# A change to a kernel

A Trainium2 kernel in raw Bass for eight cores. Each change is traced through the code before it is run; then its result is given, and at the end why.

## The inputs

From the reference program:

~~~python
D_MODEL = 1024
BATCH = 8
SEQ = 2048
DEPTH = 2
DEC_BATCH = 128
DEC_SEQ = 4
PAST_LEN = 16384
HEAD_DIM = 64
N_HEADS = D_MODEL // 128
N_KV_HEADS = 2
Q_GROUP = N_HEADS // N_KV_HEADS
WINDOW = 128
ATTN_WIDTH = N_HEADS * HEAD_DIM
KV_WIDTH = N_KV_HEADS * HEAD_DIM
SSM_WIDTH = D_MODEL // 2
GROUP_CH = 16
SSM_GROUPS = SSM_WIDTH // GROUP_CH
SSM_STATE = 64
D_FF = 4 * D_MODEL
IN_COLS = ATTN_WIDTH + 2 * KV_WIDTH + SSM_WIDTH + 2 * D_MODEL
EPS = 1e-6
DT_MIN = 0.001
DT_MAX = 0.1
NEG_INF = -1e30
def setup_inputs(seed: int = 0) -> dict:
    key = jax.random.key(seed)
    ks = jax.random.split(key, 32)
    f32 = jnp.float32
    nrm = lambda k, shape, s: jax.random.normal(k, shape, f32) * s
    rows = min(WINDOW, PAST_LEN)
    L, G, P, GC = DEPTH, SSM_GROUPS, SSM_STATE, GROUP_CH
    n_idx = jnp.arange(P, dtype=f32)
    return {
        'x_prompt': nrm(ks[0], (BATCH, SEQ, D_MODEL), 1.0),
        'x_sample': nrm(ks[1], (DEC_BATCH, DEC_SEQ, D_MODEL), 1.0),
        'cache_k': nrm(ks[2], (L, DEC_BATCH, rows, N_KV_HEADS, HEAD_DIM), 1.0),
        'cache_v': nrm(ks[3], (L, DEC_BATCH, rows, N_KV_HEADS, HEAD_DIM), 1.0),
        'state_ssm_re': nrm(ks[4], (L, DEC_BATCH, G, P), 0.5),
        'state_ssm_im': nrm(ks[5], (L, DEC_BATCH, G, P), 0.5),
        'norm1_g': 1.0 + nrm(ks[6], (L, D_MODEL), 0.02),
        'w_in': nrm(ks[7], (L, D_MODEL, IN_COLS), D_MODEL ** -0.5),
        'b_gate': nrm(ks[8], (L, 2 * D_MODEL), 0.01),
        'q_norm_g': 1.0 + nrm(ks[9], (L, HEAD_DIM), 0.02),
        'k_norm_g': 1.0 + nrm(ks[10], (L, HEAD_DIM), 0.02),
        'attn_sinks': nrm(ks[11], (L, N_HEADS), 0.5),
        'lam_re': -0.5 + nrm(ks[12], (L, G, P), 0.01),
        'lam_im': math.pi * n_idx + nrm(ks[13], (L, G, P), 0.01),
        'log_step': jax.random.uniform(ks[14], (L, G), f32, math.log(DT_MIN), math.log(DT_MAX)),
        'b_re': nrm(ks[15], (L, G, P, GC), (2 * GC) ** -0.5),
        'b_im': nrm(ks[16], (L, G, P, GC), (2 * GC) ** -0.5),
        'c_re': nrm(ks[17], (L, G, GC, P), P ** -0.5),
        'c_im': nrm(ks[18], (L, G, GC, P), P ** -0.5),
        'd_skip': nrm(ks[19], (L, SSM_WIDTH), 1.0),
        'w_glu': nrm(ks[20], (L, SSM_WIDTH, SSM_WIDTH), SSM_WIDTH ** -0.5),
        'b_glu': nrm(ks[21], (L, SSM_WIDTH), 0.01),
        'w_attn_o': nrm(ks[22], (L, ATTN_WIDTH, D_MODEL), ATTN_WIDTH ** -0.5),
        'w_ssm_o': nrm(ks[23], (L, SSM_WIDTH, D_MODEL), SSM_WIDTH ** -0.5),
        'w_out': nrm(ks[24], (L, D_MODEL, D_MODEL), D_MODEL ** -0.5),
        'norm2_g': 1.0 + nrm(ks[25], (L, D_MODEL), 0.02),
        'w_up': nrm(ks[26], (L, D_MODEL, D_FF), D_MODEL ** -0.5),
        'w_down': nrm(ks[27], (L, D_FF, D_MODEL), D_FF ** -0.5),
    }
~~~

## The kernel

This version passes the check below. Parts that the changes do not touch are left out, as marked.

~~~python
# ... lines 1 to 3 stand in the diff
import concourse.bass as bass
import concourse.mybir as mybir
from concourse.bass_utils import run_bass_kernel_spmd
F32 = mybir.dt.float32
BF16 = mybir.dt.bfloat16
I32 = mybir.dt.int32
AF = mybir.ActivationFunctionType
ALU = mybir.AluOpType
NCORES = 8
# ... lines 13 to 16 left out
L = 2
# ... lines 18 to 23 left out
P_G1, P_G2, P_BG, P_QKG, P_ESK, P_ESX, P_DSK, P_BGL, P_END = 0, 16, 32, 64, 68, 76, 84, 116, 124
# ... lines 25 to 30 left out
A_OFF = {}
# ... lines 32 to 38 left out
    def up(self, name, n=1):
        self.v[name] = self.v.get(name, 0) + n
        return self.v[name]
    def at(self, name):
        return self.v.get(name, 0)
# ... lines 44 to 47 left out
    def wait_ge(self, sem, value):
        if value > self.had.get(id(sem), 0):
            self.had[id(sem)] = value
            self.engine.wait_ge(sem, value)
def bc_mid(ap2, n):
    return ap2.unsqueeze(1).to_broadcast([ap2.shape[0], n, ap2.shape[1]])
def bc_last(ap2, n):
    return ap2.unsqueeze(2).to_broadcast([ap2.shape[0], ap2.shape[1], n])
def subs_of(b):
    return [(0, 512)] if b < 3 else [(0, 256), (256, 320)]
def width_of(b):
    return 512 if b < 3 else 576
FSUBS = [(0, 0, 512), (1, 512, 512), (2, 1024, 512), (3, 1536, 288), (3, 1824, 288)]
FUNITS = [(c, s) for c in range(8) for s in range(5)]
# ... lines 62 to 64 left out
def chunk_of(kind, i):
    if kind in ("ga", "gs", "out", "u", "q"):
        return kind + str(i // 2)
# ... lines 68 to 81 stand in the diff
        units = qk_units(b)
        for x, unit in enumerate(units):
# ... lines 84 to 103 left out
        yield from tiles(b, "so", range(4))
        for i in range(4, 8):
# ... lines 106 to 117 stand in the diff
            for m in range(8):
                yield ("dn", x - 1, m)
def make_plan():
    num, loads, last = {}, [], []
    count = 0
    for l in range(L):
        mine = {}
        def use(key, load):
            if key not in mine:
                mine[key] = len(loads)
# ... lines 128 to 134 stand in the diff
            if name is not None:
                use((b, name), ("a", l, b, name) + CHUNK[name])
# ... lines 137 to 143 stand in the diff
            if kind != "n2":
                c = FUNITS[x][0]
# ... lines 146 to 148 left out
NUM, LOADS, LAST = make_plan()
# ... lines 150 to 164 left out
        for kind, idx in (("gs", range(4)), ("glu", range(4)), ("so", range(4))):
# ... lines 166 to 177 left out
def sum_banks(blk):
    return ([6], [7], [5], [5, 4])[blk]
def build_program():
    nc = bass.Bass("TRN2", target_bir_lowering=False)
    def din(name, shape, dt=F32):
        return nc.dram_tensor(name, list(shape), dt, kind="ExternalInput").ap()
    def dout(name, shape, dt=F32):
        return nc.dram_tensor(name, list(shape), dt, kind="ExternalOutput").ap()
# ... lines 186 to 193 left out
    tab_p = din("tab_p", [L, 128, 48])
    tab_b = din("tab_b", [L, 128, 1024])
    tab_c = din("tab_c", [L, 128, 1024])
# ... lines 197 to 212 left out
    with stack:
# ... lines 214 to 217 left out
        PSUM = stack.enter_context(nc.psum_tensor("PS", [128, 8, 512], F32))
        X = sb("X", [128, 8, NT])
        WR = [sb("wr%d" % i, [128, 2048], BF16) for i in range(RING)]
        BM = sb("BM", [128, 2, 16, 128], BF16)
        CM = sb("CM", [128, 2, 16, 128], BF16)
        TM = sb("TM", [128, 16, 128], BF16)
# ... lines 224 to 227 left out
        ident = sb("ident", [128, 128])
# ... lines 229 to 232 left out
        MAGT = sb("MAGT", [128, 16, 128])
        H = sb("H", [128, 2, 8, 130], BF16)
        HM = sb("HM", [128, 2, 16])
# ... lines 236 to 238 left out
        TS = sb("TS", [128, 26, 16])
        TKI = sb("TKI", [128, 32], I32)
        XNS = [sb("XN%d" % i, [128, 8, 512 + 64 * i], BF16) for i in range(2)]
        SQ = [sb("SQ%d" % i, [128, 576], BF16) for i in range(2)]
        RS = sb("RS", [128, 576])
        def scope(prefix, shapes):
            st = ExitStack()
            out = {}
            for name, (shape, dt) in shapes.items():
                out[name] = st.enter_context(nc.sbuf_tensor(prefix + name, list(shape), dt))
            return st, out
# ... lines 250 to 253 left out
        sc2, A2 = scope("a_", dict(
            GA=([128, 8, 576], BF16), PT=([128, 2, 1152], BF16), Xc0=([128, 2, 512], BF16), Xc1=([128, 2, 512], BF16),
# ... lines 256 to 267 stand in the diff
        GA, PT, Ma, Mb = (A2[k] for k in ("GA", "PT", "Ma", "Mb"))
# ... lines 269 to 287 left out
# ... lines 288 to 296 stand in the diff
# ... lines 297 to 301 left out
        x0_in = [sem("x0_in%d" % i) for i in range(4)]
        tabx_in = sem("tabx_in")
        eb_made = sem("eb_made")
        blk_in = sem("blk_in")
        x_in = [sem("x_in%d" % i) for i in range(4)]
        tab_in = sem("tab_in")
        tab_step = sem("tab_step")
        tab_act = sem("tab_act")
        ph_step = sem("ph_step")
        bx_turned = sem("bx_turned")
        bm_out = sem("bm_out")
        k_lag = sem("k_lag")
        set_up = sem("set_up")
        pool_up = sem("pool_up")
        w_in = [sem("w_in%d" % i) for i in range(RING)]
        mm_done = sem("mm_done")
# ... lines 318 to 374 left out
        relu_done = sem("relu_done")
        hf_done = sem("hf_done")
        acc_done = sem("acc_done")
# ... lines 378 to 381 left out
        def fence(e, n):
            e.drain().then_inc(fence_in, 1)
            e.wait_ge(fence_in, FENCED * n.up("fence"))
# ... lines 385 to 388 left out
        tab_mark = {}
        def sp_program(sp):
# ... lines 391 to 398 left out
            for i in range(4):
                sp.wait_ge(x0_in[i], 16)
            def keep(names):
                for name in names:
                    li = sorted(KEPT)[n.up("kept") - 1]
# ... lines 404 to 409 stand in the diff
                    w.wait_ge(yg_in, n.at("yg_in"))
                    w.wait_ge(yg_in2, n.at("yg_in"))
                for i in range(2):
                    for d in range(4):
                        sp.dma_start(out=UP[32 * d:32 * d + 32, i::4, 0:128],
                                     in_=u_home(b)[32 * i:32 * i + 32, :, 128 * d:128 * d + 128]).then_inc(up_in, 16)
                        if b == 3:
# ... lines 417 to 434 stand in the diff
# ... lines 435 to 462 left out
                    if b == 3:
                        w.wait_ge(hs_step, 8 * (l + 1))
                        sp.dma_start(out=hs[l], in_=HS_flat).then_inc(hs_out, 16)
                        w.wait_ge(hc_step, tab_mark["hc", l])
                        sp.dma_start(out=hp[l].rearrange("p (c s) -> p c s", c=2), in_=HC[:, :, :]).then_inc(hp_out, 16)
# ... lines 468 to 477 stand in the diff
# ... lines 478 to 485 left out
        def pe_program(pe):
            n, w = Count(), Waiter(pe)
            occ = {}
            def claim(bank):
                if bank in occ:
                    w.wait_ge(*occ[bank])
# ... lines 492 to 501 left out
            def square_sums(piece, subs, banks):
                w.wait_ge(sq_done, n.up("sq"))
                for bank, (o, wd) in zip(banks, subs):
                    if piece == 0:
                        claim(bank)
                    mm = pe.matmul(PSUM[:, bank, 0:wd], lhsT=oned[:, :], rhs=SQ[piece % 2][:, o:o + wd], start=(piece == 0), stop=(piece == 7))
                mm.then_inc(mm_done, 1)
                n.up("mm")
# ... lines 510 to 534 stand in the diff
                    w.wait_ge(up_in2, n.at("up"))
                claim(6)
                claim(7)
                for i in range(4):
                    s = 4 * gi + i
                    pe.matmul(PSUM[:, 6, i * 128:(i + 1) * 128], lhsT=BM[:, 0, s, :], rhs=UP[:, s, 0:128], start=True, stop=True)
                    mm = pe.matmul(PSUM[:, 7, i * 128:(i + 1) * 128], lhsT=BM[:, 1, s, :], rhs=UP[:, s, 0:128], start=True, stop=True)
                mm.then_inc(x_done, 1)
                occ[6] = occ[7] = (xev_done, n.up("xev"))
# ... lines 544 to 586 left out
            def values(h):
                hp_ = h % 2
# ... lines 589 to 594 stand in the diff
                    pe.matmul(out[:, 128 * t:128 * t + 256], lhsT=VTO[:, 1 + t, hp_, :], rhs=Pt[:, t, :], start=(t == 0), stop=False)
                pe.matmul(out[:, 384:512], lhsT=VTO[:, 4, hp_, :], rhs=Pt[:, 3, 0:128], start=False, stop=False)
                pe.matmul(out[:, 0:128], lhsT=VTO[:, 0, hp_, :], rhs=Pt[:, 3, 128:256], start=False, stop=True).then_inc(pv_done, 1)
# ... lines 598 to 644 left out
            def block(l, b):
                subs, ns, units = subs_of(b), len(subs_of(b)), qk_units(b)
                XN = XNS[b % 2]
# ... lines 648 to 657 left out
                for x, (kind, i, si) in enumerate(units):
# ... lines 659 to 666 left out
                    if x:
# ... lines 668 to 673 stand in the diff
                    for k in range(8):
                        mm = pe.matmul(PSUM[:, bank, t * 128:(t + 1) * 128], lhsT=XN[:, k, 128 * t:128 * t + 128], rhs=Wkv[:, k, 128:256],
                                       start=(k == 0), stop=(k == 7))
                mm.then_inc(mm_done, 1)
                n.up("mm")
                occ[bank] = (v_out, n.up("v"))
                if b == 3:
                    bank = UNIT_BANKS[(len(units) + 1) % 4]
                    claim(bank)
# ... lines 683 to 690 stand in the diff
# ... lines 691 to 778 left out
            def ffn(l):
# ... lines 780 to 787 left out
                for x in range(len(FUNITS) + 1):
                    if x < len(FUNITS):
# ... lines 790 to 793 left out
                        if c == 0 and s < 4:
# ... lines 795 to 803 stand in the diff
                        c, s = FUNITS[x - 1]
                        blk, o, wd = FSUBS[s]
                        if s == 0:
                            W["dn", c] = [weights(4), weights(4)]
# ... lines 808 to 822 stand in the diff
                    square_sums(piece, subs_of(1), sum_banks(1))
                for b in range(4):
                    block(l, b)
# ... lines 826 to 834 stand in the diff
                return act.activation(out=out, in_=in_, func=AF.Copy)
            def sq_piece(number, blk, piece):
                c0, wd = 512 * blk, width_of(blk)
                w.wait_ge(mm_done, n.at("sums%d" % (piece % 2)))
                act.activation(out=SQ[piece % 2][:, 0:wd], in_=X[:, piece, c0:c0 + wd], func=AF.Square).then_inc(sq_done, 1)
                n.v["sums%d" % (piece % 2)] = number
            def rs(num7, subs, banks):
                w.wait_ge(mm_done, num7)
                w.wait_ge(xn_done, 8 * n.at("norms"))
                for bank, (o, wd) in zip(banks, subs):
                    act.activation(out=RS[:, o:o + wd], in_=PSUM[:, bank, 0:wd], func=AF.Ln, bias=EPS).then_inc(rs_ln, 1)
                for si, (o, wd) in enumerate(subs):
                    w.wait_ge(rs_ln, n.up("rs_ln"))
                    act.activation(out=RS[:, o:o + wd], in_=RS[:, o:o + wd], func=AF.Exp, scale=-0.5).then_inc(rs_done, 1)
                n.up("norms")
            def tables_first(l):
                w.wait_ge(tab_in, 16 * (l + 1))
                act.activation(out=TS[:, 2, :], in_=TS[:, 2, :], func=AF.Exp).then_inc(tab_act, 1)
            def tables_trig(l):
                w.wait_ge(tab_step, tab_mark["T1", l])
# ... lines 855 to 866 stand in the diff
                        w.wait_ge(mm_done, NUM[l, b, "u", i, si])
# ... lines 868 to 873 left out
            def states(g, gi):
                w.wait_ge(x_done, n.up("x"))
                if gi >= 2:
                    w.wait_ge(h_done, 4 * g + gi - 1)
                elif g > 0:
                    w.wait_ge(h_done, 4 * g)
                copy(Xc[gi % 2][:, :, :], PSUM[:, 6:8, :]).then_inc(xev_done, 1)
            def block(l, b):
# ... lines 882 to 904 left out
                for x in range(len(units)):
                    square(x)
                    if x:
# ... lines 908 to 913 stand in the diff
# ... lines 914 to 917 left out
                if b == 3:
                    if l > 0:
                        w.wait_ge(vf_out, 32 * l)
                    copy(VF[:, 0:128], vv[:, 3, :]).then_inc(vf_done, 1)
                copy(VTO[:, 1:5, 1, 64:128], vv[:, :, 64:128]).then_inc(v_out, 1)
                if b == 3:
                    vb = UNIT_BANKS[(len(units) + 1) % 4]
                    w.wait_ge(mm_done, num("vs", 0))
# ... lines 926 to 933 stand in the diff
# ... lines 934 to 1028 left out
            def ffn(l):
# ... lines 1030 to 1034 left out
                for x, (c, s) in enumerate(FUNITS):
# ... lines 1036 to 1038 left out
                    for j in range(4):
                        i = n.up("up")
# ... lines 1041 to 1047 stand in the diff
            act.wait_ge(par_in, 32)
            act.activation(out=par[:, P_ESK:P_DSK], in_=par[:, P_ESK:P_DSK], func=AF.Exp).then_inc(eb_made, 1)
            act.wait_ge(bias_in, 32)
# ... lines 1051 to 1071 stand in the diff
                    act.wait_ge(biasp_in, 16)
                    act.activation(out=EB[:, :, :].rearrange("p h c -> p (h c)"), in_=BIASP, func=AF.Exp).then_inc(eb_made, 1)
                    w.wait_ge(eb_made, 4)
                for b in range(4):
                    if l == 0 and b < 2:
                        w.wait_ge(x_in[b + 2], 16)
# ... lines 1078 to 1085 stand in the diff
                return dve.tensor_tensor(out=out, in0=a, in1=b, op=o)
            def stt(out, a, s, b, o0, o1):
                return dve.scalar_tensor_tensor(out=out, in0=a, scalar=s, in1=b, op0=o0, op1=o1)
            def norm(dst, blk, gcol, tiles=range(8)):
                c0, wd = 512 * blk, width_of(blk)
                if tiles[0] == 0:
                    w.wait_ge(rs_done, n.up("rs", len(subs_of(blk))))
                for k in tiles:
                    stt(dst(k), X[:, k, c0:c0 + wd], par[:, gcol + k:gcol + k + 1], RS[:, 0:wd], ALU.mult, ALU.mult).then_inc(xn_done, 1)
            def then(inst, mark=None):
                x = n.up("tab")
                inst.then_inc(tab_step, 1)
                if mark is not None:
                    tab_mark[mark] = x
                dve.wait_ge(tab_step, x)
# ... lines 1101 to 1104 left out
            def C_(out, a, mark=None):
                then(dve.tensor_copy(out=out, in_=a), mark)
# ... lines 1107 to 1115 left out
            def tables_angles(l):
# ... lines 1117 to 1125 left out
                S_(M1, ANG, math.pi, ALU.is_gt)
# ... lines 1127 to 1132 stand in the diff
                T_(T2_, SN, CS, ALU.mult)
# ... lines 1134 to 1160 left out
                T_(T1_, AP[1, 1], LR, ALU.mult)
# ... lines 1162 to 1189 stand in the diff
                    Ar, Ai = bc_last(AP[0, k], 32), bc_last(AP[1, k], 32)
# ... lines 1191 to 1201 stand in the diff
                for d0 in range(4):
                    for k in range(4 - d0):
                        d1 = d0 + k
# ... lines 1205 to 1210 stand in the diff
                j = n.up("qk")
# ... lines 1212 to 1342 left out
            def step(l, b, gi, m=1):
                if (l, b, gi) not in run:
                    run[l, b, gi] = ssm_pieces(4 * l + b, gi)
                for _ in range(m):
                    next(run[l, b, gi], None)
            def block(l, b):
                g = 4 * l + b
# ... lines 1350 to 1360 stand in the diff
                    for x in range(len(units)):
# ... lines 1362 to 1478 left out
            def ffn(l):
                def norm2(blk):
# ... lines 1481 to 1486 stand in the diff
                    blk, o, wd = FSUBS[s]
                    if c == 0 and s < 2:
                        norm2(s + 2)
                    for m in range(8):
                        i = n.up("dn")
                        w.wait_ge(mm_done, NUM[l, 9, "dn", x, m])
                        xv = X[:, m, o:o + wd]
# ... lines 1494 to 1499 stand in the diff
            dve.wait_ge(par_in, 32)
            for l in range(L):
                c = P_QKG + 2 * l
# ... lines 1503 to 1523 stand in the diff
                while n.at("load") < min(upto, len(LOADS)):
# ... lines 1525 to 1556 left out
            def phases(l):
                P4c, P4s = TS[:, 24, :], TS[:, 25, :]
                def then(inst):
                    x = n.up("ph")
                    inst.then_inc(ph_step, 1)
                    pool.wait_ge(ph_step, x)
                def T_(out, a, b, o):
                    then(pool.tensor_tensor(out=out, in0=a, in1=b, op=o))
                w.wait_ge(tab_step, tab_mark["P4", l])
                then(pool.tensor_copy(out=PHc32[:, :, 0], in_=P4c))
                then(pool.tensor_copy(out=PHs32[:, :, 0], in_=P4s))
                m = 1
                while m < 128:
                    for lo in range(0, m, 32):
                        k = min(32, m - lo)
# ... lines 1572 to 1589 stand in the diff
# ... lines 1590 to 1624 left out
            def ffn(l):
                base = PLACE["up", l, 0, 0]
                load(base + 6)
                for x, (c, s) in enumerate(FUNITS):
                    blk, o, wd = FSUBS[s]
                    if x >= 2:
                        w.wait_ge(mm_done, NUM[l, 9, "dn", x - 2, 7])
                    for j in range(4):
                        i = n.up("up")
# ... lines 1634 to 1639 stand in the diff
                        load(base + 4 * (c - 1) + 10)
                    if l < L - 1 and 8 <= x < 8 + len(A_CHUNKS):
                        name, k, cols = A_CHUNKS[x - 8]
                        part = slice(A_OFF[name], A_OFF[name] + k * cols)
                        pool.dma_start(out=wab[l + 1][:, part], in_=wa[l + 1][:, part]).then_inc(wab_cast, 16)
# ... lines 1645 to 1663 stand in the diff
# ... lines 1664 to 1672 left out
    ident = np.eye(128, dtype=np.float32)
    blk = np.zeros((128, 128), np.float32)
# ... lines 1675 to 1703 left out
    return dict(c_ident=ident, c_blk64=blk, c_biasp=biasp.reshape(128, 2048), c_biasc=biasc, c_biasnf=biasnf)
# ... lines 1705 to 1716 left out
        part = dict(u=m[:, 768:1280], kv=m[:, 512:768], q=m[:, 0:512][:, qperm], ga=m[:, 1280:2304], gs=m[:, 2304:3328],
                    ao=w_ao[l][qperm], glu=w_glu[l], so=w_so[l], out=w_out[l])
# ... lines 1719 to 1743 left out
    sp = lambda a: a.reshape(16, 128).T
    tab_p = np.zeros((L, 128, 48), np.float32)
    tab_b = np.zeros((L, 128, 2, 16, 2, 16), np.float32)
    tab_c = np.zeros((L, 128, 2, 16, 2, 16), np.float32)
# ... lines 1748 to 1762 left out
    states = [f(inp['state_ssm_re']).reshape(L, 128, 16, 128), f(inp['state_ssm_im']).reshape(L, 128, 16, 128)]
# ... lines 1764 to 1805 left out
~~~

## The check

Each version is built for the chip and then run in the instruction-level simulator with its race detector on. The run must end, and the outputs must be finite and agree with the reference within bounds. A version can fail by a data race, a semaphore race, a deadlock, NaN or inf, wrong values, a read of memory that it has not written, or a refusal by the build. The simulator fills memory that was never written with NaN and refuses most reads of bytes that still belong to an earlier tile.

## Change 1, to the kernel above

~~~diff
--- before.py
+++ after.py
@@ -1,3 +1,4 @@
+import itertools
 import math
 import numpy as np
 from contextlib import ExitStack
@@ -68,14 +69,15 @@
     if kind in ("ao", "so"):
         return kind + str(i // 4)
     return {"k": "kv", "v": "kv", "vs": "kv", "glu": "glu"}.get(kind)
-def mixing_items():
+def mixing_items(l):
     def tiles(b, kind, idx):
         for i in idx:
             for si in range(len(subs_of(b))):
                 yield (b, kind, i, si)
     for b in (0, 1):
-        for piece in range(8):
-            yield (b, "ss", piece, 0)
+        if b == 1 or l == 0:
+            for piece in range(8):
+                yield (b, "ss", piece, 0)
         if b == 0:
             yield from tiles(0, "u", range(4))
     for b in range(4):
@@ -106,12 +108,15 @@
             yield from tiles(b, "gs", [i])
             yield from tiles(b, "so", [i])
     yield from tiles(3, "out", range(8))
-def ffn_items():
+NEXT_SUMS = (37, 38)
+def ffn_items(l):
     yield ("n2", 0, 0)
     for x in range(len(FUNITS) + 1):
         if x < len(FUNITS):
             for j in range(4):
                 yield ("up", x, j)
+                if l < L - 1 and x in NEXT_SUMS:
+                    yield ("ss", 4 * (x - NEXT_SUMS[0]) + j, 0)
             if x < 3:
                 yield ("n2", x + 1, 0)
         if x >= 1:
@@ -128,7 +133,7 @@
                 loads.append(load)
                 last.append(0)
             last[mine[key]] = count
-        for b, kind, i, si in mixing_items():
+        for b, kind, i, si in mixing_items(l):
             count += 1
             num[l, b, kind, i, si] = count
             name = chunk_of(kind, i)
@@ -137,7 +142,11 @@
             if kind == "sav":
                 use((b, "ck"), ("cache", l, 0, "ck", 1, 2048))
                 use((b, "cv"), ("cache", l, 1, "cv", 1, 2048))
-        for kind, x, j in ffn_items():
+        for kind, x, j in ffn_items(l):
+            if kind == "ss":
+                count += 1
+                num[l + 1, 0, "ss", x, 0] = count
+                continue
             for piece in range(8 if kind == "n2" else 1):
                 count += 1
                 num[l, 9, kind, x, piece if kind == "n2" else j] = count
@@ -256,12 +265,12 @@
             Ma=([128, 2, 512], BF16), Mb=([128, 2, 512], BF16), Y10=([128, 512], BF16), Y11=([128, 512], BF16),
             T10=([128, 512], BF16), T11=([128, 512], BF16)))
         sc2.close()
-        sc2, TB = scope("t_", dict(BX=([128, 2, 16, 128], F32), Bi=([128, 2, 512], F32), Ci=([128, 2, 512], F32)))
+        sc2, TB = scope("t_", dict(BX0=([128, 16, 128], F32), BX1=([128, 16, 128], F32), Bi=([128, 2, 512], F32), Ci=([128, 2, 512], F32)))
         sc2.close()
         sc.close()
         sc, B = scope("b_", dict(
             XN2=([128, 8, 1600], BF16), H0=([128, 4, 512], BF16), H1=([128, 4, 512], BF16), R0=([128, 512], BF16),
-            R1=([128, 512], BF16)))
+            R1=([128, 512], BF16), BX0=([128, 16, 128], F32), Bi=([128, 2, 512], F32)))
         sc.close()
         UY, R2, KT, VTO, VS, UP = (A1[k] for k in ("UY", "R2", "KT", "VTO", "VS", "UP"))
         RSq = [A1["RSq0"], A1["RSq1"]]
@@ -288,9 +297,16 @@
         SA, SBt = ma_f[:, 0:256], ma_f[:, 256:512]
         PHc32 = CM[:, :, :, :].rearrange("p a s j -> p (a s j)").bitcast(F32).rearrange("p (s j) -> p s j", s=16)
         PHs32 = xn_flat[1][:, 0:4096].bitcast(F32).rearrange("p (s j) -> p s j", s=16)
-        PQ = UP[:, :, :].rearrange("p s j -> p (s j)")[:, 0:2048].bitcast(F32).rearrange("p (t s j) -> p t s j", t=2, s=16)
         r2_flat = R2[:, :, :].rearrange("p a b -> p (a b)")
-        TQ1, TQ2 = r2_flat[:, 0:1024].bitcast(F32), r2_flat[:, 1024:2048].bitcast(F32)
+        up_flat = UP[:, :, :].rearrange("p s j -> p (s j)").bitcast(F32)
+        h_flat = H[:, :, :, :].rearrange("p a s j -> p (a s j)").bitcast(F32)
+        bm_flat = BM[:, :, :, :].rearrange("p a s j -> p (a s j)").bitcast(F32)
+        PQ = [f[:, 0:1024].rearrange("p (t s j) -> p t s j", t=2, s=16) for f in (up_flat, h_flat)]
+        TQ1 = [r2_flat[:, 0:1024].bitcast(F32), bm_flat[:, 0:512]]
+        TQ2 = [r2_flat[:, 1024:2048].bitcast(F32), bm_flat[:, 512:1024]]
+        CI_IN = [TB["Ci"], bm_flat[:, 1024:2048].rearrange("p (c n) -> p c n", c=2)]
+        BI_IN = [TB["Bi"], B["Bi"]]
+        BXS = [[TB["BX0"], TB["BX1"]], [B["BX0"], MAGT]]
         def u_home(b):
             return UY if b == 0 else R2
         BIASP = MAGT[:, :, :].rearrange("p s j -> p (s j)")
@@ -404,6 +420,9 @@
                     assert LOADS[li][3] == name
                     w.wait_ge(w_in[li % RING], 16 * (li // RING + 1))
                     sp.dma_start(out=wab[0][:, A_OFF[name]:A_OFF[name] + 2048], in_=WR[li % RING][:, :]).then_inc(wab_out[li % RING], 16)
+            def table_inputs(l):
+                sp.dma_start(out=BI_IN[l][:, :, :], in_=tab_b[l].rearrange("p (c n) -> p c n", c=2)).then_inc(tabx_in, 16)
+                sp.dma_start(out=CI_IN[l][:, :, :], in_=tab_c[l].rearrange("p (c n) -> p c n", c=2)).then_inc(tabx_in, 16)
             def turn_u(b):
                 w.wait_ge(u_out, n.up("u", 4 * len(subs_of(b))))
                 if b > 0:
@@ -417,18 +436,16 @@
                             sp.dma_start(out=UP[32 * d:32 * d + 32, i::4, 128:144],
                                          in_=u_home(b)[32 * i:32 * i + 32, :, 512 + 16 * d:528 + 16 * d]).then_inc(up_in, 16)
             for l in range(L):
-                if l > 0:
-                    sp.dma_start(out=TS[:, 0:3, :], in_=tab_p[l].rearrange("p (a s) -> p a s", a=3)).then_inc(tab_in, 16)
-                sp.dma_start(out=TB["Bi"][:], in_=tab_b[l].rearrange("p (c n) -> p c n", c=2)).then_inc(tabx_in, 16)
-                sp.dma_start(out=TB["Ci"][:], in_=tab_c[l].rearrange("p (c n) -> p c n", c=2)).then_inc(tabx_in, 16)
                 if l == 0:
+                    table_inputs(0)
                     for b in range(1, 4):
                         c0, wd = b * 512, width_of(b)
                         sp.dma_start(out=X[:, :, c0:c0 + wd], in_=xt[:, :, c0:c0 + wd]).then_inc(x_in[b], 16)
                         if b == 1:
                             sp.dma_start(out=BIASP, in_=c_biasp[:, :]).then_inc(biasp_in, 16)
                     keep(("u0", "u1", "kv", "q0", "q1"))
-                w.wait_ge(ph_step, tab_mark["ph", l])
+                if l == 0:
+                    w.wait_ge(ph_step, tab_mark["ph", l])
                 turn_u(0)
                 for b in range(4):
                     g = 4 * l + b
@@ -468,10 +485,11 @@
                         w.wait_ge(hs_out, 16 * (l + 1))
                         w.wait_ge(hp_out, 16 * (l + 1))
                 fence(sp, n)
+                if l < L - 1:
+                    sp.dma_start(out=TS[:, 0:3, :], in_=tab_p[l + 1].rearrange("p (a s) -> p a s", a=3)).then_inc(tab_in, 16)
+                    table_inputs(l + 1)
                 sp.dma_start(out=kso[l], in_=cache_k[l][:, 4:128, :]).then_inc(shift_out, 16)
                 sp.dma_start(out=vso[l], in_=cache_v[l][:, 4:128, :]).then_inc(shift_out, 16)
-                if l < L - 1:
-                    fence(sp, n)
             for s, (blk, o, wd) in enumerate(FSUBS):
                 sp.wait_ge(acc_done, 8 * (len(FUNITS) * L - 5 + s + 1))
                 sp.dma_start(out=yt[:, :, o:o + wd], in_=X[:, :, o:o + wd]).then_inc(y_out, 16)
@@ -510,25 +528,25 @@
                 if piece == 7:
                     for bank in banks[:len(subs)]:
                         occ[bank] = (rs_ln, n.up("rs_ln"))
-            def tables(l):
-                BX, Ci = TB["BX"], TB["Ci"]
+            def turn_bx(l, c, gi):
                 w.wait_ge(tab_step, tab_mark["BX", l])
-                for c in range(2):
-                    for gi in range(4):
-                        bank = 7 - (4 * c + gi) % 2
-                        claim(bank)
-                        for i in range(4):
-                            tr = pe.transpose(out=PSUM[:, bank, i * 128:(i + 1) * 128], in_=BX[:, c, 4 * gi + i, :], identity=ident[:, :])
-                        tr.then_inc(bx_turned, 1)
-                        occ[bank] = (bm_out, n.up("bm"))
+                bank = 7 - (4 * c + gi) % 2
+                claim(bank)
+                for i in range(4):
+                    tr = pe.transpose(out=PSUM[:, bank, i * 128:(i + 1) * 128], in_=BXS[l][c][:, 4 * gi + i, :], identity=ident[:, :])
+                tr.then_inc(bx_turned, 1)
+                occ[bank] = (bm_out, n.up("bm"))
+            def lag_table(l, part):
                 w.wait_ge(tab_step, tab_mark["nCi", l])
-                claim(7)
-                for s in range(16):
+                if part == 0:
+                    claim(7)
+                for s in range(8 * part, 8 * part + 8):
                     for c in range(2):
-                        mm = pe.matmul(PSUM[:, 7, 32 * s:32 * s + 32], lhsT=BX[:, c, s, :], rhs=Ci[:, c, 32 * s:32 * s + 32],
+                        mm = pe.matmul(PSUM[:, 7, 32 * s:32 * s + 32], lhsT=BXS[l][c][:, s, :], rhs=CI_IN[l][:, c, 32 * s:32 * s + 32],
                                        start=(c == 0), stop=(c == 1))
-                mm.then_inc(k_lag, 1)
-                occ[7] = (tab_step, tab_mark["TM", l])
+                if part == 1:
+                    mm.then_inc(k_lag, 1)
+                    occ[7] = (tab_step, tab_mark["TM", l])
             def ssm_x(b, gi):
                 if gi == 0:
                     w.wait_ge(up_in, n.up("up", 128 * (2 if b == 3 else 1)))
@@ -589,6 +607,7 @@
                 bank = 4 + hp_
                 w.wait_ge(eb_done, n.up("eb"))
                 w.wait_ge(v_out, n.at("v"))
+                w.wait_ge(pool_up, 2 * (n.at("blk") // 4 + 1))
                 claim(bank)
                 out, Pt = PSUM[:, bank, :], PT[:, hp_, 0:1024].rearrange("p (t c) -> p t c", t=4)
                 for t in (0, 2, 1):
@@ -668,6 +687,8 @@
                         stat(x - 1)
                     if x == 1 and b > 0:
                         ssm_x(b, 1)
+                    if b == 0 and l > 0 and x in (1, 4):
+                        ssm_x(b, x // 4)
                 bank = UNIT_BANKS[len(units) % 4]
                 claim(bank)
                 for t in range(4):
@@ -683,8 +704,12 @@
                     group(PSUM[0:64, bank, 0:128], [(XN[:, k, 512:576], Wkv[:, k, 128:256]) for k in range(8)])
                     occ[bank] = (v_out, n.up("v"))
                 stat(len(units) - 1)
-                if b == 0:
-                    tables(l)
+                if b == 0 and l == 0:
+                    for c in range(2):
+                        for gi in range(4):
+                            turn_bx(l, c, gi)
+                    lag_table(l, 0)
+                    lag_table(l, 1)
                     ssm_x(b, 0)
                     ssm_x(b, 1)
                 Wo = None
@@ -795,9 +820,11 @@
                             w.wait_ge(xn_done, 8 * n.up("norms"))
                         for j in range(4):
                             i = n.up("up_mm")
-                            if i > 3:
-                                w.wait_ge(relu_done, i - 3)
+                            claim(i % 3)
                             group(PSUM[:, i % 3, 0:wd], [(cols(W["up", c][j // 2], j, k, 2), x2(blk, k, o, wd)) for k in range(8)])
+                            occ[i % 3] = (relu_done, i)
+                            if l < L - 1 and x in NEXT_SUMS:
+                                square_sums(4 * (x - NEXT_SUMS[0]) + j, subs_of(0), sum_banks(0))
                         if c == 0 and s < 3:
                             norm2(s + 1)
                     if x >= 1:
@@ -808,15 +835,21 @@
                         w.wait_ge(hf_done, 4 * n.up("hf"))
                         for m in range(8):
                             i = n.up("dn_mm")
-                            if i > 3:
-                                w.wait_ge(acc_done, i - 3)
+                            claim(3 + i % 3)
                             group(PSUM[:, 3 + i % 3, 0:wd], [(cols(W["dn", c][m // 4], m, j, 4), Hf[(x - 1) % 2][:, j, 0:wd]) for j in range(4)])
+                            occ[3 + i % 3] = (acc_done, i)
+                    if l < L - 1 and x in (25, 26):
+                        lag_table(l + 1, x - 25)
+                    if l < L - 1 and 29 <= x < 33:
+                        for k in range(2 * (x - 29), 2 * (x - 29) + 2):
+                            turn_bx(l + 1, k // 4, k % 4)
             w.wait_ge(set_up, 3)
             w.wait_ge(blk_in, 16)
             w.wait_ge(par_in, 32)
             for l in range(L):
-                for piece in range(8):
-                    square_sums(piece, subs_of(0), sum_banks(0))
+                if l == 0:
+                    for piece in range(8):
+                        square_sums(piece, subs_of(0), sum_banks(0))
                 for _ in project_u(0):
                     pass
                 for piece in range(8):
@@ -826,9 +859,6 @@
                 fence(pe, n)
                 occ.clear()
                 ffn(l)
-                assert n.at("mm") == max(v for k, v in NUM.items() if k[0] == l)
-                if l < L - 1:
-                    fence(pe, n)
         def act_program(act):
             n, w = Count(), Waiter(act)
             def copy(out, in_):
@@ -855,12 +885,9 @@
                 act.activation(out=TS[:, 3, :], in_=TS[:, 4, :], func=AF.Exp).then_inc(tab_act, 1)
                 w.wait_ge(tab_step, tab_mark["ANG", l])
                 act.activation(out=TS[:, 10:12, :], in_=TS[:, 6:8, :], func=AF.Sin).then_inc(tab_act, 1)
-            def tables_bm(l):
-                for c in range(2):
-                    for gi in range(4):
-                        x = n.up("bx")
-                        w.wait_ge(bx_turned, x)
-                        copy(BM[:, c, 4 * gi:4 * gi + 4, :], PSUM[:, 7 - (4 * c + gi) % 2, :].rearrange("p (s j) -> p s j", s=4)).then_inc(bm_out, 1)
+            def tables_bm(c, gi):
+                w.wait_ge(bx_turned, n.up("bx"))
+                copy(BM[:, c, 4 * gi:4 * gi + 4, :], PSUM[:, 7 - (4 * c + gi) % 2, :].rearrange("p (s j) -> p s j", s=4)).then_inc(bm_out, 1)
             def u_copies(l, b):
                 for i in range(4):
                     for si, (o, wd) in enumerate(subs_of(b)):
@@ -908,6 +935,8 @@
                         root(x - 1)
                     if x == 1 and b > 0:
                         states(g, 1)
+                    if b == 0 and l > 0 and x in (1, 4):
+                        states(g, x // 4)
                 w.wait_ge(mm_done, num("v", 0))
                 vb = UNIT_BANKS[len(units) % 4]
                 vv = PSUM[:, vb, :].rearrange("p (t c) -> p t c", t=4)
@@ -926,8 +955,10 @@
                     copy(VF[0:64, 128:256], PSUM[0:64, vb, 0:128]).then_inc(vf_done, 1)
                     copy(VS[:, :], PSUM[0:64, vb, 0:128]).then_inc(v_out, 1)
                 root(len(units) - 1)
-                if b == 0:
-                    tables_bm(l)
+                if b == 0 and l == 0:
+                    for c in range(2):
+                        for gi in range(4):
+                            tables_bm(c, gi)
                     states(g, 0)
                     states(g, 1)
                 def exps(h):
@@ -1041,7 +1072,25 @@
                         w.wait_ge(mm_done, NUM[l, 9, "up", x, j])
                         if i > 2:
                             w.wait_ge(hf_done, i - 2)
+                        if l < L - 1 and (x, j) == (NEXT_SUMS[0], 0):
+                            w.wait_ge(acc_done, 8 * 36)
+                            for piece in range(2):
+                                sq_piece(NUM[l + 1, 0, "ss", piece, 0], 0, piece)
                         act.activation(out=B["R%d" % (j % 2)][:, 0:wd], in_=PSUM[:, i % 3, 0:wd], func=AF.Relu).then_inc(relu_done, 1)
+                        if l < L - 1 and x in NEXT_SUMS:
+                            piece = 4 * (x - NEXT_SUMS[0]) + j + 2
+                            if piece < 8:
+                                sq_piece(NUM[l + 1, 0, "ss", piece, 0], 0, piece)
+                    if l < L - 1:
+                        if x == 3:
+                            tables_first(l + 1)
+                        if x == 6:
+                            tables_trig(l + 1)
+                        if 30 <= x < 34:
+                            for k in range(2 * (x - 30), 2 * (x - 30) + 2):
+                                tables_bm(k // 4, k % 4)
+                        if x == NEXT_SUMS[1]:
+                            rs(NUM[l + 1, 0, "ss", 7, 0], subs_of(0), sum_banks(0))
                     if c == 0 and s < 3:
                         squares(s + 1, range(2, 8))
                         rs(NUM[l, 9, "n2", s + 1, 7], subs_of(s + 1), [6, 7])
@@ -1051,21 +1100,21 @@
             act.activation(out=EBc[:], in_=BIASC, func=AF.Exp).then_inc(eb_made, 1)
             act.activation(out=EBn[:], in_=BIASN, func=AF.Exp).then_inc(eb_made, 1)
             for l in range(L):
-                tables_first(l)
-                for i in range(4):
-                    if l == 0 and i % 2 == 0:
-                        w.wait_ge(x0_in[i // 2], 16)
-                    sq_piece(NUM[l, 0, "ss", i, 0], 0, i)
-                tables_trig(l)
-                for i in range(4, 8):
-                    if l == 0 and i % 2 == 0:
-                        w.wait_ge(x0_in[i // 2], 16)
-                    sq_piece(NUM[l, 0, "ss", i, 0], 0, i)
-                rs(NUM[l, 0, "ss", 7, 0], subs_of(0), sum_banks(0))
+                if l == 0:
+                    tables_first(l)
+                    for i in range(8):
+                        if i % 2 == 0:
+                            w.wait_ge(x0_in[i // 2], 16)
+                        sq_piece(NUM[l, 0, "ss", i, 0], 0, i)
+                        if i == 3:
+                            tables_trig(l)
+                    rs(NUM[l, 0, "ss", 7, 0], subs_of(0), sum_banks(0))
                 for _ in u_copies(l, 0):
                     pass
                 if l == 0:
                     w.wait_ge(x_in[1], 16)
+                else:
+                    w.wait_ge(acc_done, 8 * len(FUNITS) * l)
                 for i in range(8):
                     sq_piece(NUM[l, 1, "ss", i, 0], 1, i)
                 if l == 0:
@@ -1078,8 +1127,6 @@
                     block(l, b)
                 fence(act, n)
                 ffn(l)
-                if l < L - 1:
-                    fence(act, n)
         def dve_program(dve):
             n, w = Count(), Waiter(dve)
             def tt(out, a, b, o):
@@ -1127,6 +1174,7 @@
                 then(stt(ANG, M1, -TWO_PI, ANG, ALU.mult, ALU.add))
                 S_(M1, ANG, -math.pi, ALU.is_lt)
                 then(stt(ANG, M1, TWO_PI, ANG, ALU.mult, ALU.add), ("ANG", l))
+                yield
                 w.wait_ge(tab_act, 3 * l + 3)
                 T_(P4c, CS, CS, ALU.mult)
                 T_(P4s, SN, SN, ALU.mult)
@@ -1162,28 +1210,32 @@
                 T_(T2_, T3_, LI, ALU.mult)
                 T_(T1_, T1_, T2_, ALU.subtract)
                 T_(CI, T1_, TS[:, 8, :], ALU.mult)
+                yield
             def sv(ap2):
                 return ap2.rearrange("p (s c) -> p s c", s=16)
-            q1, q2 = sv(TQ1[:, 0:512]), sv(TQ2[:, 0:512])
             def tables_b(l):
-                BX, Bi, Ci = TB["BX"], TB["Bi"], TB["Ci"]
+                BX, Bi = BXS[l], BI_IN[l]
+                q1, q2 = sv(TQ1[l]), sv(TQ2[l])
                 w.wait_ge(tabx_in, 32 * (l + 1))
                 Br, Bm = sv(Bi[:, 0, :]), sv(Bi[:, 1, :])
-                bx = lambda c, d: BX[:, c, :, 32 * d:32 * d + 32]
+                bx = lambda c, d: BX[c][:, :, 32 * d:32 * d + 32]
                 CRb, CIb = bc_last(CR, 32), bc_last(CI, 32)
                 def cmul(outr, outi, ar, ai, br, bi, mark=None):
                     T_(q1, ar, br, ALU.mult)
                     T_(q2, ai, bi, ALU.mult)
                     T_(outr, q1, q2, ALU.subtract)
+                    yield
                     T_(q1, ar, bi, ALU.mult)
                     T_(q2, ai, br, ALU.mult)
                     T_(outi, q1, q2, ALU.add, mark)
-                cmul(bx(0, 3), bx(1, 3), Br, Bm, CRb, CIb)
+                    yield
+                yield from cmul(bx(0, 3), bx(1, 3), Br, Bm, CRb, CIb)
                 for k in range(1, 4):
-                    cmul(bx(0, 3 - k), bx(1, 3 - k), bx(0, 3), bx(1, 3), bc_last(AP[0, k], 32), bc_last(AP[1, k], 32),
-                         ("BX", l) if k == 3 else None)
+                    yield from cmul(bx(0, 3 - k), bx(1, 3 - k), bx(0, 3), bx(1, 3), bc_last(AP[0, k], 32), bc_last(AP[1, k], 32),
+                                    ("BX", l) if k == 3 else None)
             def tables_c(l):
-                Ci = TB["Ci"]
+                Ci = CI_IN[l]
+                q1, q2 = sv(TQ1[l]), sv(TQ2[l])
                 Cr, Cm = sv(Ci[:, 0, :]), sv(Ci[:, 1, :])
                 w.wait_ge(ph_step, tab_mark["ph", l])
                 for k in range(1, 5):
@@ -1191,11 +1243,14 @@
                     T_(q1, Cr, Ar, ALU.mult)
                     T_(q2, Cm, Ai, ALU.mult)
                     T_(CM[:, 0, :, 32 * (k - 1):32 * k], q1, q2, ALU.subtract)
+                    yield
                     T_(q1, Cr, Ai, ALU.mult)
                     T_(q2, Cm, Ar, ALU.mult)
                     then(stt(CM[:, 1, :, 32 * (k - 1):32 * k], q1, -1.0, q2, ALU.mult, ALU.subtract))
+                    yield
                 S_(Ci[:, 1, :], Ci[:, 1, :], -1.0, ALU.mult, ("nCi", l))
                 then(dve.memset(HC[:, :, :], 0.0))
+                yield
             def tables_t(l):
                 w.wait_ge(k_lag, l + 1)
                 kl = PSUM[:, 7, :].rearrange("p (s c) -> p s c", s=16)
@@ -1205,6 +1260,13 @@
                         q_ = 3 - k
                         C_(TM[32 * d0:32 * d0 + 32, :, 32 * d1:32 * d1 + 32], kl[32 * q_:32 * q_ + 32, :, :],
                            ("TM", l) if (d0, k) == (3, 0) else None)
+                    if d0 == 0 and k == 3:
+                        yield
+                yield
+            def tables_magt():
+                C_(MAGT[:, :, :], bc_last(MAG4, 128))
+                then(dve.memset(MAGT[:, :, 0:1], 0.0))
+                then(dve.memset(HM[:, :, :], 0.0))
             def qk_norm(l, b, x):
                 kind, i, si = qk_units(b)[x]
                 o, wd = subs_of(b)[si]
@@ -1350,11 +1412,17 @@
                 subs, ns, units = subs_of(b), len(subs_of(b)), qk_units(b)
                 num = lambda kind, i, si=0: NUM[l, b, kind, i, si]
                 n.up("up", 128 * (2 if b == 3 else 1))
-                if b == 0:
+                if b == 0 and l == 0:
                     for x in range(len(units)):
                         qk_norm(l, b, x)
-                    tables_t(l)
+                    for _ in tables_t(l):
+                        pass
                     step(l, b, 0, 7)
+                elif b == 0:
+                    for x in range(len(units)):
+                        qk_norm(l, b, x)
+                        if x >= 2:
+                            step(l, b, 0, (2, 2, 3)[x - 2])
                 else:
                     step(l, b, 0)
                     left = [(0, 2), (1, 1), (1, 1), (1, 1), (1, 1)]
@@ -1481,6 +1549,31 @@
                     c0, wd = 512 * blk, width_of(blk)
                     dst = (lambda k: XNS[0][:, k, 0:512]) if blk == 0 else (lambda k: B["XN2"][:, k, c0 - 512:c0 - 512 + wd])
                     norm(dst, blk, P_G2 + 8 * l)
+                def next_tables(l, x):
+                    if x == 4:
+                        work["angles"] = tables_angles(l)
+                        next(work["angles"])
+                    if x == 6:
+                        next(work["angles"])
+                    if x == 7:
+                        work["b"] = tables_b(l)
+                    if 7 <= x < 15:
+                        next(work["b"])
+                    if x == 19:
+                        work["c"] = tables_c(l)
+                    if 19 <= x < 23:
+                        next(work["c"])
+                        next(work["c"])
+                    if x == 23:
+                        next(work["c"])
+                    if x == 26:
+                        work["t"] = tables_t(l)
+                    if x in (26, 27):
+                        next(work["t"])
+                    if x == 34:
+                        w.wait_ge(bx_turned, 8 * (l + 1))
+                        tables_magt()
+                work = {}
                 norm2(0)
                 norm2(1)
                 for x, (c, s) in enumerate(FUNITS):
@@ -1494,6 +1587,11 @@
                         if c > 0:
                             w.wait_ge(acc_done, i - 40)
                         tt(xv, xv, PSUM[:, 3 + i % 3, 0:wd], ALU.add).then_inc(acc_done, 1)
+                    if l < L - 1:
+                        next_tables(l + 1, x)
+                        if x == NEXT_SUMS[0]:
+                            w.wait_ge(acc_done, 8 * 36)
+                            norm(lambda k: XNS[0][:, k, 0:512], 0, P_G1 + 8 * (l + 1))
             dve.memset(ones[:], 1.0).then_inc(set_up, 1)
             dve.memset(oned[:], 1.0 / D).then_inc(set_up, 1)
             dve.memset(TM[:], 0.0).then_inc(set_up, 1)
@@ -1503,21 +1601,21 @@
                 dve.tensor_scalar(out=par[:, c:c + 1], in0=par[:, c:c + 1], scalar1=0.125, scalar2=None, op0=ALU.mult).then_inc(set_up, 1)
             w.wait_ge(set_up, 3 + L)
             for l in range(L):
-                tables_angles(l)
-                norm(lambda k: XNS[0][:, k, 0:512], 0, P_G1 + 8 * l)
-                tables_b(l)
-                tables_c(l)
-                w.wait_ge(ph_step, tab_mark["ph", l])
-                w.wait_ge(eb_made, 4)
-                C_(MAGT[:, :, :], bc_last(MAG4, 128))
-                then(dve.memset(MAGT[:, :, 0:1], 0.0))
-                then(dve.memset(HM[:, :, :], 0.0))
+                if l == 0:
+                    for _ in tables_angles(l):
+                        pass
+                    norm(lambda k: XNS[0][:, k, 0:512], 0, P_G1 + 8 * l)
+                    for _ in itertools.chain(tables_b(l), tables_c(l)):
+                        pass
+                    w.wait_ge(ph_step, tab_mark["ph", l])
+                    w.wait_ge(eb_made, 4)
+                    tables_magt()
+                else:
+                    w.wait_ge(acc_done, 8 * len(FUNITS) * l)
                 for b in range(4):
                     block(l, b)
                 fence(dve, n)
                 ffn(l)
-                if l < L - 1:
-                    fence(dve, n)
         def pool_program(pool):
             n, w = Count(), Waiter(pool)
             def load(upto):
@@ -1572,18 +1670,21 @@
                         a_c, a_s = PHc32[:, :, lo:lo + k], PHs32[:, :, lo:lo + k]
                         b_c = PHc32[:, :, m - 1:m].to_broadcast([128, 16, k])
                         b_s = PHs32[:, :, m - 1:m].to_broadcast([128, 16, k])
-                        p, q = PQ[:, 0, :, 0:k], PQ[:, 1, :, 0:k]
+                        p, q = PQ[l][:, 0, :, 0:k], PQ[l][:, 1, :, 0:k]
                         T_(p, a_c, b_c, ALU.mult)
                         T_(q, a_s, b_s, ALU.mult)
                         T_(PHc32[:, :, m + lo:m + lo + k], p, q, ALU.subtract)
                         T_(p, a_c, b_s, ALU.mult)
                         T_(q, a_s, b_c, ALU.mult)
                         T_(PHs32[:, :, m + lo:m + lo + k], p, q, ALU.add)
+                        yield
                     m *= 2
                 then(pool.tensor_copy(out=PH[:, 0, :, :], in_=PHc32))
+                yield
                 then(pool.tensor_copy(out=PH[:, 1, :, :], in_=PHs32))
                 then(pool.tensor_copy(out=P4c, in_=PHc32[:, :, 127]))
                 then(pool.tensor_copy(out=P4s, in_=PHs32[:, :, 127]))
+                yield
             def block(l, b):
                 g = 4 * l + b
                 ns = len(subs_of(b))
@@ -1634,6 +1735,10 @@
                         w.wait_ge(relu_done, i)
                         R = B["R%d" % (j % 2)]
                         pool.tensor_tensor(out=B["H%d" % (x % 2)][:, j, 0:wd], in0=R[:, 0:wd], in1=R[:, 0:wd], op=ALU.mult).then_inc(hf_done, 1)
+                    if l < L - 1 and x == 9:
+                        turned = phases(l + 1)
+                    if l < L - 1 and 9 <= x < 19:
+                        next(turned)
                     if s == 4:
                         load(base + 4 * c + 8)
                     if s == 0 and c > 0:
@@ -1645,19 +1750,21 @@
             load(6)
             pool.dma_start(out=blk64[:], in_=c_blk64[:, :]).then_inc(blk_in, 16)
             for l in range(L):
+                if l > 0:
+                    w.wait_ge(mm_done, NUM[l - 1, 9, "up", len(FUNITS) - 1, 3])
                 pool.memset(KT[:, 0:128], 0.0).then_inc(carried, 1)
                 pool.memset(VTO[:, 0, :, :], 0.0).then_inc(carried, 1)
-                pool.memset(VTO[:, 1:5, 0, 64:128], 1.0)
+                pool.memset(VTO[:, 1:5, 0, 64:128], 1.0).then_inc(pool_up, 1)
                 pool.memset(VTO[:, 1:5, 1, 0:64], 1.0).then_inc(pool_up, 1)
                 load_to(l, 0, "ga0")
-                phases(l)
+                if l == 0:
+                    for _ in phases(l):
+                        pass
                 turn_u(0)
                 for b in range(4):
                     block(l, b)
                 fence(pool, n)
                 ffn(l)
-                if l < L - 1:
-                    fence(pool, n)
         for l_ in range(L):
             tab_mark["ph", l_] = (l_ + 1) * (2 + 6 * 8 + 4)
         dve_program(nc.vector)
~~~

### Trace

**1. Hunks in order.**
- Plan: `mixing_items(l)` drops block 0's "ss" for l=1; `ffn_items(0)` puts eight "ss" at x=37, 38.
- Buffers: layer 1's BX is `B["BX0"]` plus `MAGT`, Bi is `B["Bi"]`, Ci and TQ are `BM`, PQ is `H`.
- SP: table DMAs for l+1 follow the mid-layer fence; end-of-layer fence dropped; the `ph_step` wait stays for l=0 only.
- PE: `turn_bx` (banks 6, 7), `lag_table` (bank 7), claims on banks 0-5, `pool_up` wait, earlier `ssm_x`.
- ACT: tables at x=3, 6, 30-33; squares at 37, 38; `rs` at 38.
- DVE: `next_tables`, early norm at 37, steps interleaved with `qk_norm`.
- Pool: `phases` at x=9-18, memsets behind an `mm_done` wait, two `pool_up` increments per layer.

**2. Views.** BM is 2·16·128 = 4096 bf16, so 2048 fp32: TQ1 0:512, TQ2 512:1024, Ci 1024:2048, disjoint. H is 2080 bf16 = 1040 fp32, and PQ takes 1024 = 2·16·32. MAGT has BX's shape. Scope B grows by 8192 + 4096 to 48128 bytes; A1's sizes are left out, so no total can be formed. A2 alone, which lies beyond A1, is 9216+4608+4096+4096+2048+2048 = 26112. All views stay fp32 for the matmuls and transposes.

**3. Do the new DMAs overwrite live layer-0 data?** `fence(sp, n)` precedes the TS, Bi and BM transfers, and it waits for every engine's drain. HC, cleared at DVE x=23, is covered by `w.wait_ge(hp_out, 16 * (l + 1))` before that fence. DVE reads Bi only after `tabx_in` reaches 64, both DMAs in full.

**4. Generator counts.** `phases` yields at m=1,2,4,8,16,32 once and at 64 twice, then twice more: 10, against x=9..18. The increments are 2+48+4 = 54, the formula of `tab_mark["ph"]`. `tables_b` yields 8, for x=7..14. `tables_c` yields 8 plus 1, for 19..22 twice and 23 once. `tables_t` yields 2, for 26 and 27. `tables_angles` yields 2, for 4 and 6. None is left unfinished and none raises StopIteration.

**5. Can the table chain deadlock?** ACT x=3 makes the first exp; DVE x=4 reaches ANG; ACT x=6 waits on ANG, and DVE's x=4 needs only PE's dn 4 in trip 5. DVE x=6 waits `tab_act` from ACT x=6. Pool x=9 waits P4. DVE x=19 waits `ph_step` from Pool x=18, which needs dn 16. PE trip 25 waits nCi from DVE x=23, which needs dn 23 in PE trip 24. DVE x=26 waits `k_lag` from PE trip 26. Each wait looks back, so the chain is acyclic.

**6. Are BM and MAGT overwritten too soon?** ACT's `copy(BM[...])` destroys TQ and Ci. It waits `bx_turned`; PE issues every turn after `lag_table`, and matmuls complete in order, as the Trainium skill's TensorE page states. DVE's last TQ use precedes nCi. MAGT is refilled at x=34 after `w.wait_ge(bx_turned, 8 * (l + 1))` = 16. CM over PHc32 is guarded by `ph_step` in `tables_c`, and XNS[1]'s next writer is DVE after the same wait.

**7. Banks 6 and 7.** `lag_table` part 0 claims 7 and part 1 leaves `occ[7]` at TM. Turn k=0 in PE trip 29 claims 7, so it waits for DVE's copies at x=26, 27. Turn k=2 in trip 30 waits bm_out 1, given by ACT after its own trip-30 relus; those ups were issued before. Turn k=7 uses bank 6. The first `square_sums` of trip 37 claims 6 and so waits bm_out for k=7, which also orders PE's later reads of BM. TM and CM were ordered by the claim and by nCi.

**8. Sums at x=37, 38.** The plan numbers up(37,0), ss 0, up(37,1), ss 1 and so on; PE issues the same. ACT squares 0 and 1 before relu (37,0), then 2..5, one after each of the four relus of 37, and 6, 7 in 38. Piece 2 waits NUM of ss 0, already issued by PE. `acc_done` 288 covers units 0..35, and unit 35 is c=7, s=0, so columns 0:512 of X are final. Not circular: dn 35 is issued in PE trip 36.

**9. The early norm.** DVE after dn 37 waits `rs_done`, from ACT after trip 38; ACT needs ss 7, ahead of dn 37 on PE, and hf at 38 needs dn 36. DVE later resumes for dn 38. XNS[0]'s last feed-forward read is up 35, completed before dn 37's `mm_done`. RS is guarded by `xn_done`.

**10. Banks 0-5 across the dropped fence.** `occ[i % 3] = (relu_done, i)` and `occ[3 + i % 3] = (acc_done, i)` replace i-3, and the entries carry over into layer 1's claims. After `occ.clear()` at the mid-layer fence no earlier reader remains.

**11. Which layer-1 writers now lack a fence?** ACT's UY copies wait for layer 1's u matmuls, behind every feed-forward matmul, and PE's dn 39 waited `hf_done`, so R reads are past too. SP's `turn_u` waits `u_out`, so UP follows; PQ[1] is H, hence the removed `ph_step` wait had no object left in UP. Pool's KT and VTO memsets wait up(39,3), which ends all XN2 reads but not dn 38 and 39 reading H0 and H1. Harmless if KT and VTO lie inside XN2's first 25600 bytes; A1's order is left out.

**12. X.** ACT and DVE wait `acc_done` 320 before layer 1's blocks, which orders ACT's squares of block 1 behind DVE's final adds.

**13. `pool_up`.** `values` waits 2·(blk//4+1): 2 in layer 0 and 4 in layer 1 if "blk" counts finished blocks. A count raised at block start would demand 4 in block 3 of layer 0 and hang. The line that raises it is left out, as are any other waiters.

**14. Early `ssm_x`.** Block 0 has 5 units, so x=1 and 4 give gi 0 and 1, and DVE's (2,2,3) covers x=2..4, the former 7 steps. ACT's `states` wait h_done 16, met by layer 0. Does claim(7) at x=1 deadlock on block 1's sums? Its `rs` must run on ACT before the unit loop. The old order already needed it before `tables_bm`; the place left out ahead of the loop (lines 882 to 904) fits, though it is not printed. `tables_first` and `rs` keep their counters in step.

**15. Weighing.** Every printed wait closes. The riskiest new access is Pool's KT and VTO memset without a fence, closed by `w.wait_ge(mm_done, NUM[l - 1, 9, "up", len(FUNITS) - 1, 3])` if the layout is as the names suggest. The residue is that layout (a race), "blk" (a hang) and the place of block 1's `rs` (a hang). The forecast is a pass.

Verdict before the run: it passes the check (chance of passing: 69 in 100).

### Result

The version passed the check. It also gave the right result on a Trainium2 chip.

## Why change 1 passed

A near version failed with a data race:

~~~text
RaceCondition: Single-core race (core 0)
READ(a_VTO) without proper synchronization with prior op WRITE(a_VTO) which is Pool instruction #554, but this READ is only synchronized with Pool instructions through #553.
Prior Instruction I-8626 :  PL Memset out=[dt.bfloat16@a_VTO_set+320:[[1280, 128], [256, 4], [1, 64]]] mode=Const constant=16256 
Current Instruction I-16600 :  PE Matmult out=[dt.float32@PS_set+2048:[[4096, 128], [1, 256]]] in=[dt.bfloat16@a_PT_set:[[2304, 128], [1, 256]], dt.bfloat16@a_VTO_set+256:[[1280, 128], [1, 128]]] start_tensor_calc=True stop_tensor_calc=False tile_size=(128, 128) tile_position=(0, 0) 
~~~

From that version to this one:

~~~diff
--- before.py
+++ after.py
@@ -608,4 +608,5 @@
                 w.wait_ge(eb_done, n.up("eb"))
                 w.wait_ge(v_out, n.at("v"))
+                w.wait_ge(pool_up, 2 * (n.at("blk") // 4 + 1))
                 claim(bank)
                 out, Pt = PSUM[:, bank, :], PT[:, hp_, 0:1024].rearrange("p (t c) -> p t c", t=4)
@@ -1754,5 +1755,5 @@
                 pool.memset(KT[:, 0:128], 0.0).then_inc(carried, 1)
                 pool.memset(VTO[:, 0, :, :], 0.0).then_inc(carried, 1)
-                pool.memset(VTO[:, 1:5, 0, 64:128], 1.0)
+                pool.memset(VTO[:, 1:5, 0, 64:128], 1.0).then_inc(pool_up, 1)
                 pool.memset(VTO[:, 1:5, 1, 0:64], 1.0).then_inc(pool_up, 1)
                 load_to(l, 0, "ga0")
~~~

The place most easily broken is `VTO`. In layer 1, Pool sets its constant halves, and the PE's `values` reads them as weights.

In the earlier kernel `phases(l)` came after these memsets on Pool. SP held `turn_u(0)` on `w.wait_ge(ph_step, tab_mark["ph", l])`, and the PE's `ssm_x` then waited `up_in`. That chain ordered the reads, and layer 0 keeps it. For layer 1 the change moves `phases(l + 1)` into the feed-forward, ahead of the memsets, and limits SP's wait to `l == 0`, so `ph_step` no longer says anything about them.

The near version shows this. Its write at `a_VTO_set+320`, 4 runs of 64 with step 256, is `VTO[:, 1:5, 0, 64:128]`, which carried no increment. The read at +256 into bank 4 is the first matmul of `values` for an even head, `VTO[:, 1, 0, :]`. It was ordered only through Pool #553, one short of #554. The pair lies in layer 1: in layer 0 only `load(6)`, one DMA and two memsets stand ahead of this memset in Pool's program, far short of 553 instructions, and layer 0 keeps its chain.

Here that memset increments `pool_up`, and `values` waits `2 * (n.at("blk") // 4 + 1)`: 2 in layer 0 and 4 in layer 1, if `blk` counts finished blocks. The rule that an unwaited cross-engine write is a race comes from the message. The separate chip result was also right.

The trace in hindsight. The pass was foreseen, but the deciding risk was only partly reached. Step 13 looked at the new `pool_up` wait only as a possible hang. Step 15 called the memset "closed by" the `mm_done` wait, which orders it after the last up matmuls but not before the PE's read in `values`; the `pool_up` wait does that.

Step 7 is false in "waits bm_out 1": layer 0 has already made 8 increments, so the turn of k=2 waits for 9.

Step 3's reach of the fence, step 11's layout, step 13's `blk` and step 14's place of `rs` rested on left-out lines. The result settles these doubts for the simulator: no race over that layout and no hang was reported. The chip run gave right values.

To carry over. When work that used to follow a write on one engine is moved ahead of it, check which waits on that work also ordered the write for another engine's reader, and that each such write is now covered by an increment and a wait.
